# A change to a kernel

A Trainium2 kernel in Tile. Each change is traced through the code before it is run; then its result is given, and at the end why.

## The inputs

From the reference program:

~~~python
D_MODEL = 1024
BATCH = 1
SEQ = 1024
DEPTH = 1
DEC_BATCH = 8
DEC_SEQ = 1
PAST_LEN = 8192
PAGE_SIZE = 128
D_CONV = D_MODEL
CONV_A_W = 3
N_HEADS = 8
HEAD_K = 128
HEAD_V = 128
D_K = N_HEADS * HEAD_K
D_V = N_HEADS * HEAD_V
D_QKV = 2 * D_K + D_V
CONV_B_W = 4
CHUNK = 64
EPS = 1e-6
IN_SIZES = (D_CONV, D_CONV, D_CONV, D_CONV, D_QKV, D_V, N_HEADS, N_HEADS, D_MODEL, D_MODEL)
IN_COLS = sum(IN_SIZES)
kernel_name = "hybrid_shortconv_gdn_decode_step"
_drawn_inputs = setup_inputs
def setup_inputs(seed: int = 0) -> dict:
    key = jax.random.key(seed)
    ks = jax.random.split(key, 24)
    f32 = jnp.float32
    def nrm(k, shape, s):
        return jax.random.normal(k, shape, f32) * s
    dt = jnp.exp(jax.random.uniform(ks[14], (DEPTH, N_HEADS), f32, np.log(1e-3), np.log(1e-1)))
    dt_bias = dt + jnp.log(-jnp.expm1(-dt))
    return {
        "x_prompt": nrm(ks[0], (BATCH, SEQ, D_MODEL), 1.0),
        "x_sample": nrm(ks[1], (DEC_BATCH, DEC_SEQ, D_MODEL), 1.0),
        "c_prompt": nrm(ks[2], (BATCH, D_MODEL), 1.0),
        "c_sample": nrm(ks[3], (DEC_BATCH, D_MODEL), 1.0),
        "state_conv_a": nrm(ks[4], (DEPTH, DEC_BATCH, CONV_A_W - 1, D_CONV), 1.0),
        "state_conv_qkv": nrm(ks[5], (DEPTH, DEC_BATCH, CONV_B_W - 1, D_QKV), 1.0),
        "state_delta": nrm(ks[6], (DEPTH, DEC_BATCH, N_HEADS, HEAD_K, HEAD_V), 0.1),
        "ada_w": nrm(ks[7], (DEPTH, D_MODEL, 3 * D_MODEL), 0.5 * D_MODEL ** -0.5),
        "ada_b": nrm(ks[8], (DEPTH, 3 * D_MODEL), 0.01),
        "norm_pre": 1.0 + nrm(ks[9], (DEPTH, D_MODEL), 0.05),
        "w_in": nrm(ks[10], (DEPTH, D_MODEL, IN_COLS), D_MODEL ** -0.5),
        "conv_a_w": nrm(ks[11], (DEPTH, CONV_A_W, D_CONV), CONV_A_W ** -0.5),
        "conv_b_w": nrm(ks[12], (DEPTH, CONV_B_W, D_QKV), CONV_B_W ** -0.5),
        "a_log": jnp.log(jax.random.uniform(ks[13], (DEPTH, N_HEADS), f32, 1.0, 16.0)),
        "dt_bias": dt_bias,
        "onorm_w": 1.0 + nrm(ks[15], (DEPTH, HEAD_V), 0.05),
        "w_out_a": nrm(ks[16], (DEPTH, D_CONV, D_MODEL), D_CONV ** -0.5),
        "w_out_b": nrm(ks[17], (DEPTH, D_V, D_MODEL), D_V ** -0.5),
        "w_o": nrm(ks[18], (DEPTH, D_MODEL, D_MODEL), D_MODEL ** -0.5),
        "norm_post": 1.0 + nrm(ks[19], (DEPTH, D_MODEL), 0.05),
    }
def setup_inputs(seed=0):
    import zlib
    import numpy as np
    out = dict(_drawn_inputs(seed))
    spreads = {}
    factors = {'ada_b': 2.714, 'onorm_w': 6.181, 'norm_post': 3.626}
    for name, (base, spread) in spreads.items():
        noise = np.random.default_rng([zlib.crc32(name.encode()), seed]).standard_normal(out[name].shape)
        drawn = base * np.exp(spread * noise) if base else spread * noise
        out[name] = __import__('jax').numpy.asarray(drawn.astype(out[name].dtype))
    for name, factor in factors.items():
        out[name] = (out[name] * factor).astype(out[name].dtype)
    return out
~~~

## The kernel

This version passes the check below. Parts that the changes do not touch are left out, as marked.

~~~python
from contextlib import ExitStack
import concourse.bass as bass
import concourse.tile as tile
from concourse import mybir
from concourse.masks import make_identity
from concourse._compat import with_exitstack
F32 = mybir.dt.float32
F32R = mybir.dt.float32r
I32 = mybir.dt.int32
AF = mybir.ActivationFunctionType
ALU = mybir.AluOpType
PSUM = bass.MemoryType.PSUM
DRAM = bass.MemoryType.DRAM
P = 128
D = 1024
NK = 8
S = 1024
NB = 8
NT = S + NB
NH = 8
C = 128
NC = S // C
GW = 344
GROUPS = [(0, GW), (GW, GW), (2 * GW, GW)]
# ... lines 25 to 29 left out
COL_H, COL_C, COL_B, COL_Z, COL_Q, COL_K, COL_V = 0, 1024, 2048, 3072, 4096, 5120, 6144
COL_ZB, COL_BA, COL_GA, COL_GB = 7168, 8192, 8208, 9232
BIG = 1.0e30
NT4 = 6
DYN = 2048
HT = NT // 2
PW = HT // 2
NSL, NSR = 22, 7
SAME = 130.0
CROSS = 60.0
SLK = 450.0
SG = 3
RG = ((0, 344), (344, 344), (688, 336))
NAW = 8
NAH = 3
FG = (4, 1, 1, 1)
X_LEAD = 4
X_NEXT = 8
NGR = ((0, 5), (5, 9))
A_LEAD = 2
A_NEXT = 4
NDV = (0, 1, 2, 3, 4, 5, 6, 7)
HDV = ()
XDV = (0, 2, 4, 6)
WKS = (slice(0, 4), slice(4, 8))
CHV = ((0, 528), (528, 1056))
class Sched:
    def __init__(self):
        self.clk = dict.fromkeys(("V", "A", "PE", "GP", "SY", "DMA"), 0.0)
        self.cur = None
        self.chain = True
        self.table = None
        self.cold, self.run = True, 0.0
    def note(self, eng, cost, lat=0.0):
        if self.cur:
            ready = self.cur.t + (CROSS if self.cur.eng != eng else 0.0 if eng == "PE" else SAME)
        else:
            ready = self.clk["PE"] + CROSS if eng in "VA" else 0.0
        t = max(self.clk[eng], ready)
        if eng == "PE" and self.cold:
            if t > self.clk[eng] + 300.0:
                self.run = t
# ... lines 72 to 85 left out
        self.cur.t, self.cur.eng = max(self.cur.t, t), None
# ... lines 87 to 89 left out
        self.cur.t = max([self.cur.t] + [self.clk[e] for e in engs])
        self.cur.eng = None
# ... lines 92 to 138 left out
):
    nc = tc.nc
    sched = Sched()
    V, A, PE, GP, SY = (Paced(e, n, sched) for e, n in (
        (nc.vector, "V"), (nc.scalar, "A"), (nc.tensor, "PE"), (nc.gpsimd, "GP"), (nc.sync, "SY")))
    cpool = ctx.enter_context(tc.tile_pool(name="const", bufs=1, side="left"))
    wpool = ctx.enter_context(tc.tile_pool(name="weights", bufs=2, side="left"))
    dram = ctx.enter_context(tc.tile_pool(name="scratch", bufs=1, space=DRAM))
    psum = {}
    def ps_main():
        return psum["pm"].tile([P, 512], F32, tag="pm", name="pm_t")
    def ps_aux():
        return psum["pa"].tile([P, 512], F32, tag="pa", name="pa_t")
    def tt(out, a, b, op):
        V.tensor_tensor(out=out, in0=a, in1=b, op=op)
# ... lines 154 to 160 left out
    def store(out, in_):
        sched.loose()
        SY.dma_start(out=out, in_=in_)
        sched.loose(False)
    def act(out, in_, func, **kw):
        A.activation(out=out, in_=in_, func=func, **kw)
    def split(hi, lo, src):
        A.copy(out=hi, in_=src)
# ... lines 169 to 173 left out
        for _ in range(3):
# ... lines 175 to 193 left out
    GP.affine_select(out=triu, in_=ones, pattern=[[1, P]], compare_op=ALU.is_ge, fill=0.0, base=0,
                     channel_multiplier=-1)
    m_strict = cpool.tile([P, P], F32, name="m_strict")
    GP.memset(m_strict, 0.0)
    GP.affine_select(out=m_strict, in_=m_strict, pattern=[[-1, P]], compare_op=ALU.is_gt, fill=BIG, base=0,
                     channel_multiplier=1)
    m_causal = cpool.tile([P, P], F32, name="m_causal")
    GP.memset(m_causal, 0.0)
    GP.affine_select(out=m_causal, in_=m_causal, pattern=[[1, P]], compare_op=ALU.is_ge, fill=-BIG, base=0,
                     channel_multiplier=-1)
# ... lines 204 to 212 left out
    cP = cpool.tile([P, NK, 64], F32R, name="cP")
# ... lines 214 to 224 left out
    yB_s = cpool.tile([P, NH, NB], F32, name="yB_s")
    gsc = dram.tile([NC * NH, C], F32, name="gsc")
    smp = dram.tile([2, NB, NH], F32, name="smp")
    gatesc = dram.tile([9, D], F32, name="gatesc")
    sA = dram.tile([NH, NC, 4, 32, 32], F32, name="sA")
    sT = dram.tile([NH, NC, 4, 32, 32], F32, name="sT")
    gBsc = dram.tile([NK, P, NT], F32, name="gBsc")
# ... lines 232 to 237 stand in the diff
        PE.transpose(out, in_, ident[:n, :n])
    xpool = tc.alloc_tile_pool(name="xpool", bufs=1, side="right")
    xh = xpool.tile([P, NK, NT], F32R, name="xh")
    xl = xpool.tile([P, NK, NT], F32R, name="xl")
    tap_b = lambda t, w: vecs[:, 32 + w * 24 + t:33 + w * 24 + t]
    tap_a = lambda t, w: vecs2[:, w * 8 + t:w * 8 + t + 1]
    onorm = vecs2[:, 24:25]
    bg = []
    def startup(jobs):
        sp = tc.alloc_tile_pool(name="start", bufs=1, side="left")
        pb = tc.alloc_tile_pool(name="startp", bufs=1, space=PSUM)
# ... lines 249 to 251 left out
        cx = sp.tile([64, D], F32, name="cx")
        rows = sp.tile([P, P], F32, name="rows")
        rows2 = sp.tile([25, P], F32, name="rows2")
        hrow = sp.tile([P, D], F32, name="hrow")
        xs = [sp.tile([P, D], F32, name=f"xs{i}") for i in range(8)] + [cx[32:32 + NB]]
        xsT = sp.tile([P, NK, NB], F32, name="xsT")
        GP.memset(hrow, 0.0)
        V.memset(cP.bitcast(F32), 0.0)
        cT = sp.tile([P, NK, 64], F32, name="cT")
        GP.memset(cT, 0.0)
        SY.dma_start(out=cx[0:NB, :], in_=c_sample)
        SY.dma_start(out=cx[NB:9, :], in_=c_prompt)
        SY.dma_start(out=xs[8], in_=x_sample[:, 0, :])
        A.dma_start(out=rows[0:24, :], in_=ada_b[0].rearrange("(t p) -> t p", p=P))
        A.dma_start(out=rows[24:32, :], in_=norm_pre[0].rearrange("(t p) -> t p", p=P))
        A.dma_start(out=rows[32:128, :], in_=conv_b_w[0].rearrange("w (t p) -> (w t) p", p=P))
        A.dma_start(out=rows2[0:24, :], in_=conv_a_w[0].rearrange("w (t p) -> (w t) p", p=P))
        A.dma_start(out=rows2[24:25, :], in_=onorm_w)
# ... lines 270 to 276 left out
        def load_ada(i0, i1):
            for g, w, hf in units[i0:i1]:
                c0 = (D if w == 0 else 0) + 2 * g * P
                r_ = aw[g, w, hf] = sp.tile([P, 4, 256], F32, tag="aw", name="aw", bufs=NAW)
# ... lines 281 to 307 left out
        pt = bank(7)
# ... lines 309 to 311 left out
        A.copy(out=cP[:, :, 0:9], in_=cT[:, :, 0:9])
        tt(cP[:, :, 32:41], cT[:, :, 0:9], cP[:, :, 0:9].bitcast(F32), ALU.subtract)
        pt = bank(6)
# ... lines 315 to 326 left out
        def norm_gen():
# ... lines 328 to 331 left out
            for r0, r1 in NGR:
# ... lines 333 to 339 left out
                sr = ss[:, r0:r1]
# ... lines 341 to 363 left out
        parts = {}
        def split_gen():
            for g in range(4):
                for w, hf in ((0, 0), (0, 1), (1, 0), (1, 1)):
                    raw = aw[g, w, hf]
                    yield from until(("a", g, w, hf))
                    if 2 * w + hf < 4 - FG[g]:
                        yield
                        hi = sp.tile([P, 4, 256], F32R, tag="ahi", name="ahi", bufs=NAH)
                        lo = sp.tile([P, 4, 256], F32R, tag="alo", name="alo", bufs=NAH)
# ... lines 374 to 441 left out
        def mdl_gen():
            hx = {}
            for k in range(NK):
# ... lines 445 to 454 left out
                for half in range(2):
# ... lines 456 to 458 left out
                    src, a_, b_ = xb.pop((k, half)), s1[:, k, 8:9], sh[:, k, 8:9]
# ... lines 460 to 474 left out
        def main_gen():
            for k in range(NK):
# ... lines 477 to 480 left out
                _, hi, lo = wq[0]
                for ps, (g0, gn) in zip(acc, GROUPS):
                    gs = slice(g0, g0 + gn)
# ... lines 484 to 513 left out
        sched.cold = False
        return pb, acc
    def step(e):
        sched.cur = e
        sched.chain = True
# ... lines 519 to 523 left out
        sched.cur = None
        sched.chain = True
    def slot():
        for e in list(bg):
            if e.t + e.slk <= sched.clk["PE"]:
                step(e)
    def start(gen):
        bg.append(Strand(gen, sched.cur.t if sched.cur else sched.clk["PE"]))
    def finish(gen):
        for e in list(bg):
            while e in bg and e.gen is gen:
                step(e)
    def force(cond):
        n = 0
        while not cond():
            e = min(bg, key=lambda e: e.t)
            sched.clk["PE"] = max(sched.clk["PE"], e.t)
            for e in list(bg):
                if e.t <= sched.clk["PE"]:
                    t0 = e.t
                    step(e)
                    if e.t == t0:
                        e.t += 100.0
            n += 1
            assert n < 100000, "a strand never ends"
    def flag(*key):
        return lambda: flags.get(key)
    class Slots:
# ... lines 552 to 554 left out
        def extend(self, pool, tag, n, width):
            self.free += [(pool, f"{tag}{i}", width) for i in range(n)]
        def ready(self, n=1):
            return len(self.free) >= n
# ... lines 559 to 561 left out
        def get(self, name, w):
            i = min((i for i in self.free if i[2] >= w), key=lambda i: i[2])
            self.free.remove(i)
            t = i[0].tile([P, i[2]], F32, tag=i[1], name=name)
            v = t[:, :w]
            self.held[id(v)] = (i, v)
            return v
        def give(self, v):
            self.free.append(self.held.pop(id(v))[0])
    class Rows:
        def __init__(self, rows, part):
            self.rows, self.part = rows, part
        def __getitem__(self, i):
            return self.rows[i[1]][self.part][i[0], i[2]]
    def when(*conds):
        while not all(c() for c in conds):
            yield
    wq = {}
    def w_load(jobs, i):
        if i >= len(jobs):
            return
        w_ap, c0, n = jobs[i][0:3]
        raw = wpool.tile([P, NK, P], F32, tag="wraw", name="wraw", bufs=3)
        SY.dma_start(out=raw[:, :, :n], in_=w_ap[0, :, c0:c0 + n].rearrange("(k p) c -> p k c", p=P))
        wq[i] = [raw, None, None]
    def w_split(jobs, i, lo):
        if i >= len(jobs):
            return
        e, n = wq[i], jobs[i][2]
        if not lo:
            e[1] = wpool.tile([P, NK, P], F32R, tag="whi", name="whi", bufs=2)
            for ks in WKS:
                A.copy(out=e[1][:, ks, :n], in_=e[0][:, ks, :n])
        else:
            e[2] = wpool.tile([P, NK, P], F32R, tag="wlo", name="wlo", bufs=2)
            for ks in WKS:
                tt(e[2][:, ks, :n], e[0][:, ks, :n], e[1][:, ks, :n].bitcast(F32), ALU.subtract)
    def run(jobs, first, stop):
        for i in range(first, stop):
            w_ap, c0, n, src, before, evac, after = jobs[i]
            if before:
                before()
            if i + 2 < stop:
                w_load(jobs, i + 2)
            _, hi, lo = wq.pop(i)
            rh, rl = src()
            for gi, (g0, gn) in enumerate(GROUPS):
                ps = ps_main()
                for k in range(NK):
                    if isinstance(rh, Rows):
                        force(lambda: k in rh.rows)
                    PE.matmul(ps[:n, :gn], lhsT=hi[:, k, :n], rhs=rh[:, k, g0:g0 + gn], start=k == 0, stop=False)
                    PE.matmul(ps[:n, :gn], lhsT=hi[:, k, :n], rhs=rl[:, k, g0:g0 + gn], start=False, stop=False)
                    PE.matmul(ps[:n, :gn], lhsT=lo[:, k, :n], rhs=rh[:, k, g0:g0 + gn], start=False,
                              stop=k == NK - 1)
                    if k < NK - 1:
                        slot()
                    if gi == 1 and k in (1, 4) and i + 1 < stop:
                        w_split(jobs, i + 1, k == 4)
                evac(gi, g0, gn, ps)
                if gi == 2 and after:
                    after()
                slot()
# ... lines 625 to 627 left out
    jobs = []
# ... lines 629 to 632 left out
        pt = ps_aux()
# ... lines 634 to 643 left out
        SY.dma_start(out=al, in_=a_log.to_broadcast([P, NH]))
        SY.dma_start(out=db, in_=dt_bias.to_broadcast([P, NH]))
# ... lines 646 to 667 left out
        pt = ps_aux()
# ... lines 669 to 680 left out
        pt = ps_aux()
# ... lines 682 to 684 left out
        SY.dma_start(out=gsc, in_=gcr)
        act(u[:NB, 0, :], xg[:NB, 8, :], AF.Exp)
        SY.dma_start(out=smp[0], in_=u[:NB, 0, :])
        SY.dma_start(out=smp[1], in_=beta[:NB, 8, :])
        SY.dma_start(out=gbs.rearrange("p a b h -> p (a b h)"),
                     in_=smp.rearrange("a b h -> (a b h)").unsqueeze(0).to_broadcast([P, 2 * NB * NH]))
        flags["ba"] = True
    flags = {}
# ... lines 693 to 732 left out
        SY.dma_start(out=gcB, in_=gsc.rearrange("(c h) i -> h c i", h=NH)[h].unsqueeze(0).to_broadcast([P, NC, C]))
# ... lines 734 to 750 left out
        st.update(gcB=gcB, DB=DB, DA=DA)
    junk = lambda: bp.tile([P, C], F32, tag="junk", name="junk", bufs=1)
    def delta_gen(h, st):
# ... lines 754 to 764 left out
        for src, sq in ((0, ssk), (1, ssq)):
# ... lines 766 to 791 left out
        for half in range(2):
# ... lines 793 to 799 left out
            for c2 in (2 * half, 2 * half + 1):
                pt = ps_aux().rearrange("p (c n) -> p c n", c=2)
                for i in range(2):
                    cs = slice((2 * c2 + i) * C - half * 512, (2 * c2 + i + 1) * C - half * 512)
# ... lines 804 to 826 left out
        SY.dma_start(out=Tt, in_=sA[h].rearrange("c b r j -> (c b) r j"))
        t_at, sched.cur.t = sched.cur.t, t_kk
        vp = bp.tile([P, NC, C], F32, tag="vp", name="vp", bufs=2)
        for half in range(2):
# ... lines 831 to 845 left out
        sched.cur.t = max(sched.cur.t, t_at)
# ... lines 847 to 858 left out
        SY.dma_start(out=sT[h].rearrange("c b r j -> (c b) r j"), in_=Tt)
# ... lines 860 to 862 left out
        SY.dma_start(out=Tn, in_=sT[h].rearrange("c b r j -> (b r) c j"))
# ... lines 864 to 876 left out
        for p in range(2):
            b1 = slice(64 * p, 64 * p + 32)
            b2 = slice(64 * p + 32, 64 * p + 64)
# ... lines 880 to 884 left out
        for p in (0, 1):
            b1 = slice(64 * p, 64 * p + 32)
            b2 = slice(64 * p + 32, 64 * p + 64)
# ... lines 888 to 901 left out
        pt = ps_aux().rearrange("p (c j) -> p c j", j=64)
        for c in range(NC):
            PE.matmul(pt[0:64, c, :], lhsT=DB[64:128, c, 0:64], rhs=U[64:128, c, 64:128], start=True, stop=True)
        A.copy(out=Qs[0:64], in_=pt[0:64])
        flags[("inv", h)] = True
        yield
        pt = ps_aux().rearrange("p (c j) -> p c j", j=64)
        for c in range(NC):
            PE.matmul(pt[0:64, c, :], lhsT=T11[:, c, :], rhs=Qs[0:64, c, :], start=True, stop=True)
        A.copy(out=U[0:64, :, 64:128], in_=pt[0:64])
# ... lines 912 to 918 left out
        for c in range(NC):
            cs = slice(c * C, (c + 1) * C)
# ... lines 921 to 962 left out
        yb = on_
        for half in range(2):
# ... lines 965 to 976 left out
        st = {}
# ... lines 978 to 999 left out
        st = {}
# ... lines 1001 to 1009 left out
        st = {}
# ... lines 1011 to 1060 left out
    def sample_gen(h):
# ... lines 1062 to 1066 left out
        SY.dma_start(out=s0, in_=state_delta[0, :, h].rearrange("b d e -> d b e"))
        kk, qq = qs_s[:, h, :, 0], qs_s[:, h, :, 1]
# ... lines 1069 to 1073 left out
        pt = ps_aux()
# ... lines 1075 to 1084 left out
        tt(ks, kk, rk_, ALU.mult)
# ... lines 1086 to 1091 left out
        pq = ps_aux()
# ... lines 1093 to 1096 left out
        pqv = pq[:, 0:2 * NB].rearrange("p (n t) -> p n t", t=2)
        r, t_ = sm("r"), sm("t")
        o_ = os_all[:, h, :]
        tt(r, pqv[:, :, 0], fk, ALU.mult)
        tt(r, v_s[:, h, :], r, ALU.subtract)
        tt(r, r, be_, ALU.mult)
        tt(o_, pqv[:, :, 1], fq, ALU.mult)
# ... lines 1104 to 1110 stand in the diff
        rT = bp.tile([NB, P], F32, tag="sm_rT", name="sm_rT")
        V.tensor_copy(out=rT, in_=pt[:NB, 0:P])
        SY.dma_start(out=rsc[h], in_=rT)
        rB = rB_.rearrange("p (b e) -> p b e", e=C)
        SY.dma_start(out=rB, in_=rsc[h].unsqueeze(0).to_broadcast([P, NB, C]))
        yield
        for b in range(NB):
# ... lines 1118 to 1121 left out
        store(n_delta_s[0, :, h].rearrange("b d e -> d b e"), s0)
        T4.give(s0_)
        T4.give(rB_)
        flags["smp", h] = True
    def sample_norm_gen():
        while not flags.get(("smp", NH - 1)):
# ... lines 1128 to 1133 left out
        pt = ps_aux()
# ... lines 1135 to 1139 left out
        store(yBsc[:, :, S:NT].rearrange("h p n -> p h n"), yB_s)
    def conv_state_gen(branch):
        if branch == "b":
            SY.dma_start(out=n_conv_qkv_s[0, :, 0:2, :], in_=state_conv_qkv[0, :, 1:3, :])
            which = (last_q, 11, 24, n_conv_qkv_p, n_conv_qkv_s, 2)
        else:
            SY.dma_start(out=n_conv_a_s[0, :, 0, :], in_=state_conv_a[0, :, 1, :])
            which = (last_a, 10, NK, n_conv_a_p, n_conv_a_s, 1)
        for src, n, nt, o_p, o_s, row in (which,):
            for t0 in range(0, nt, 4):
                pt = ps_aux()
                for t in range(4):
                    transpose(pt[:n, t * P:(t + 1) * P], src[:, t0 + t, :])
                while not T4.ready():
                    yield
                lq = T4.get("lq", 512)
                A.copy(out=lq[:n], in_=pt[:n, :])
                cs = slice(t0 * P, (t0 + 4) * P)
                store(o_p[0, 0, :, cs], lq[0:n - NB, :])
                store(o_s[0, :, row, cs], lq[n - NB:n, :])
                T4.give(lq)
                yield
    def rowgate_gen():
        for c0, n in RG:
            pt = ps_aux()
            for k in range(NK):
                yield from when(lambda: T4.ready(2))
                r_, v_ = T4.get("rg_r", NT), T4.get("rg", NT)
                raw, hi, lo = r_[:, 0:n], v_[:, 0:n].bitcast(F32R), v_[:, GW:GW + n].bitcast(F32R)
                SY.dma_start(out=raw, in_=ada_w[0, k * P:(k + 1) * P, 2 * D + c0:2 * D + c0 + n])
                yield
                A.copy(out=hi, in_=raw)
                yield
                tt(lo, raw, hi.bitcast(F32), ALU.subtract)
                yield
                PE.matmul(pt[:64, 0:n], lhsT=cP[:, k, :], rhs=hi, start=k == 0, stop=False)
                PE.matmul(pt[:64, 0:n], lhsT=cP[:, k, :], rhs=lo, start=False, stop=k == NK - 1)
                T4.give(v_)
                T4.give(r_)
            yield from when(lambda: T4.ready())
            v_ = T4.get("rg_g", NT)
            g, ab, npw = (v_[:9, i * GW:i * GW + n] for i in range(3))
            SY.dma_start(out=ab, in_=ada_b[:, 2 * D + c0:2 * D + c0 + n].to_broadcast([9, n]))
            SY.dma_start(out=npw, in_=norm_post[:, c0:c0 + n].to_broadcast([9, n]))
            yield
            A.copy(out=g, in_=pt[32:41, 0:n])
            tt(g, g, pt[0:9, 0:n], ALU.add)
            tt(g, g, ab, ALU.add)
            tt(g, g, npw, ALU.mult)
# ... lines 1189 to 1194 stand in the diff
    gates = [(COL_GB, t, gBsc) for t in range(NK)] + [(COL_GA, t, gAsc) for t in range(NK)]
    for h in range(NH):
        i0 = len(jobs)
        st_h = head_jobs(h)
        if h:
            hook(i0, lambda h=h: start(sample_gen(h - 1)))
        for g in gates[2 * h:2 * h + 2]:
            gate_job(*g)
        zb_job(h, st_h)
    iga = len(jobs)
    pools = {}
    T = {}
    for t in range(SG):
        branch_a_jobs(t)
    hook(iga, lambda: (start(sample_gen(NH - 1)), start(sample_norm_gen()), start(conv_state_gen("b"))))
    unit = [-2]
    made, blocks = {}, {}
    PROD = ("P1", "P2", "P6", "P7", "P4", "P5", "P3")
    ACOL = (COL_H, COL_C, COL_B, COL_Z)
# ... lines 1214 to 1261 stand in the diff
        def halves(b, k, v):
            if k % 2 == 0:
                yield from when(lambda: T4.ready(2))
                out[b].append((T4.get("thi", NT), T4.get("tlo", NT)))
            hi, lo = (part(v_, k).bitcast(F32R) for v_ in out[b][-1])
            A.copy(out=hi, in_=v)
            yield
            tt(lo, v, hi.bitcast(F32), ALU.subtract)
            if k == 3:
                blocks[b] = [v_ for p_ in zip(*out[b]) for v_ in p_]
            yield
        for k in range(4):
            yield from when(lambda: T4.ready(3))
            a, b = fa[k], fb[k] = T4.get("qa", NT), T4.get("qb", NT)
            if k % 2 == 0:
                t1[k // 2] = T4.get("q1", NT)
# ... lines 1278 to 1281 left out
            t_ = part(t1[k // 2], k)
            tt(t_, a[:, HT:NT], a[:, 0:HT], ALU.subtract)
            tt(a[:, HT:NT], b[:, HT:NT], a[:, HT:NT], ALU.subtract)
            yield
            tt(b[:, HT:NT], b[:, HT:NT], t_, ALU.subtract)
# ... lines 1287 to 1289 left out
        for b, src in (("T3", fa), ("T4", fb)):
# ... lines 1291 to 1294 left out
        for i in range(2):
            hi, lo = (x_[:, 2 * i:2 * i + 2, HT:NT] for x_ in (xh, xl))
# ... lines 1297 to 1303 left out
    def operand(p, k, half):
        o = half * PW
        if p in ("P6", "P7", "P4"):
            parts = blocks[{"P6": "T2", "P7": "T3", "P4": "T4"}[p]]
            o += (k % 2) * HT
            return [parts[2 * i + k // 2][:, o:o + PW].bitcast(F32R) for i in range(2)]
        k0, o0 = {"P1": (0, 0), "P2": (4, 0), "P5": (0, HT), "P3": (4, HT)}[p]
        return [x_[:, k0 + k, o0 + o:o0 + o + PW] for x_ in (xh, xl)]
    def finish_group(t, tiles):
# ... lines 1313 to 1317 left out
        V.tensor_copy(out=last_a[:, t, 2:10], in_=c[:, S:NT])
        hv = hist_a[:, t, :].rearrange("p (b w) -> p b w", w=2)
        yield
        for w in (1, 0):
            d = 2 - w
            stt(h[:, d:S], c[:, 0:S - d], tap_a(t, w), h[:, d:S], ALU.mult, ALU.add)
            stt(h[:, S:NT], hv[:, :, w], tap_a(t, w), h[:, S:NT], ALU.mult, ALU.add)
            yield
        T4.give(c)
        tt(h, h, b, ALU.mult)
        T4.give(b)
        act(z, z, AF.Silu)
        yield
        tt(h, h, z, ALU.mult)
        store(yAsc[t], h)
# ... lines 1333 to 1356 stand in the diff
                        ps = banks[4 * (n % 2) + 2 * q + half]
                        for k in range(4):
                            xh_, xl_ = operand(p, k, half)
                            PE.matmul(ps[:, :PW], lhsT=whi[:, 4 * q + k, :], rhs=xh_, start=k == 0, stop=False)
                            PE.matmul(ps[:, :PW], lhsT=whi[:, 4 * q + k, :], rhs=xl_, start=False, stop=False)
# ... lines 1362 to 1383 stand in the diff
        T4.extend(alloc("m", "left"), "sl", NSL, NT)
        raw = {}
        for g in (weight_load(raw), weight_gen(raw), block_gen()):
            start(g)
    def products_next():
        unit[0] = -1
    isp = len(jobs)
    hook(isp - 3, to_products)
    hook(isp - 1, products_next)
    def load_rows(key, ysc):
        for k in range(NK):
            yield from when(lambda: T4.ready(3))
            raw, hi, lo = (T4.get(n_, NT) for n_ in ("yraw", "yhi", "ylo"))
            SY.dma_start(out=raw, in_=ysc[k])
            yield
            A.copy(out=hi.bitcast(F32R), in_=raw)
            yield
            tt(lo.bitcast(F32R), raw, hi, ALU.subtract)
            T4.give(raw)
# ... lines 1403 to 1409 stand in the diff
    def sig_gen(dst, src):
        SY.dma_start(out=dst, in_=src)
        yield
        act(dst, dst, AF.Sigmoid)
    sigs = {}
# ... lines 1415 to 1438 stand in the diff
            raw, lo, hi = (T4.get(n_, D) for n_ in ("wor", "wol", "woh"))
            SY.dma_start(out=raw, in_=w_o[0, t * P:(t + 1) * P, :])
            yield
            A.copy(out=hi.bitcast(F32R), in_=raw)
            yield
            tt(lo.bitcast(F32R), raw, hi, ALU.subtract)
            T["wo", t] = (hi.bitcast(F32R), lo.bitcast(F32R))
            T4.give(raw)
            yield
    ioa = len(jobs)
    for t in range(NK):
# ... lines 1450 to 1458 stand in the diff
            tt(T["mrg"][:, t, gs], T["mrg"][:, t, gs], sg[:, gs], ALU.add)
            if gi == 2:
                T4.give(sg)
        jobs.append((w_out_a, t * P, P, lambda: [Rows(rows["ya"], i) for i in range(2)], oa_before, oa_evac,
                     (lambda: drop_rows("ya")) if t == NK - 1 else None))
    hook(ioa + 1, lambda: start(wo_gen()))
    pb, acc = startup(jobs)
    T4 = Slots(alloc("t4", "left"), "t4", NT4, CY)
    bp = tc.alloc_tile_pool(name="bpool", bufs=1, side="left")
    raws = [bp.tile([P, CW], F32, name=f"raw{i}") for i in range(2)]
    for r_ in raws:
        GP.memset(r_[:, 0:3], 0.0)
    U = bp.tile([P, NC, C], F32, name="U")
    T11 = bp.tile([64, NC, 64], F32, name="T11")
    GP.memset(U, 0.0)
    GP.memset(T11, 0.0)
    for gi, (g0, gn) in enumerate(GROUPS):
        jobs[0][5](gi, g0, gn, acc[gi])
    pb.release()
    psum["pa"] = tc.alloc_tile_pool(name="pa", bufs=4, space=PSUM)
    psum["pm"] = tc.alloc_tile_pool(name="pm", bufs=4, space=PSUM)
    jobs[0][6]()
    wb_ = T4.get("wbh", NK * 48)
    wbh = wb_.rearrange("p (k n) -> p k n", n=48).bitcast(F32R)
    V.memset(wbh.bitcast(F32), 0.0)
    A.copy(out=wbh[:, :, 0:16], in_=wba)
    tt(wbh[:, :, 32:48], wba, wbh[:, :, 0:16].bitcast(F32), ALU.subtract)
    ba_ = T4.get("ba", NT)
    ba = ba_[:48]
    wq.pop(0)
    w_load(jobs, 2)
    for g0, gn in GROUPS:
        ps = ps_main()
        for k in range(NK):
            PE.matmul(ps[:48, :gn], lhsT=wbh[:, k, :], rhs=xh[:, k, g0:g0 + gn], start=k == 0, stop=False)
            PE.matmul(ps[:48, :gn], lhsT=wbh[:, k, :], rhs=xl[:, k, g0:g0 + gn], start=False, stop=k == NK - 1)
            slot()
        A.copy(out=ba[:, g0:g0 + gn], in_=ps[:48, :gn])
    T4.give(wb_)
# ... lines 1498 to 1505 stand in the diff
    SY.dma_start(out=gtp, in_=gatesc[NB:9, :].to_broadcast([P, D]))
    SY.dma_start(out=gts, in_=gatesc[0:NB, :])
    order = [8] + list(range(8))
    pre = {}
    def prep(j):
        i = order[j]
        n = P if i < 8 else NB
        xr = S_.get("xr", D)
        SY.dma_start(out=xr[:n], in_=x_prompt[0, i * P:(i + 1) * P, :] if i < 8 else x_sample[:, 0, :])
        if i == 8:
            held = []
            mh = ml = cP[:, :, 0:40]
            for ks in (slice(0, 7), slice(7, 8)):
                split(cP[:, ks, 0:NB], cP[:, ks, 32:40], mrg[:, ks, S:NT])
        else:
            held = [S_.get("mh", D), S_.get("ml", D)]
            mh, ml = (v.bitcast(F32R).rearrange("p (k c) -> p k c", c=P) for v in held)
            split(mh[:, :, :n], ml[:, :, :n], mrg[:, :, i * P:i * P + n])
        pre[j] = (i, n, xr, mh, ml, held + [xr])
    prep(0)
    for j in range(9):
        i, n, xr, mh, ml, held = pre.pop(j)
        po = [ps_main(), ps_main()]
# ... lines 1529 to 1533 left out
        for half in range(2):
# ... lines 1535 to 1544 left out
            if i == 8:
                lo_ = sq_[:NB, 512:1024]
# ... lines 1547 to 1560 left out
        for half in range(2):
# ... lines 1562 to 1580 left out
def kernel(**inputs):
# ... lines 1582 to 1586 left out
    for name in _INS:
        a = _np.ascontiguousarray(inputs[name])
        arrays[f"in_{name}_dram"] = a
        args.append(nc.dram_tensor(f"in_{name}_dram", a.shape, mybir.dt.from_np(a.dtype), kind="ExternalInput").ap())
    for i, shape in enumerate(_OUTS):
        args.append(nc.dram_tensor(f"out_{i}_dram", shape, F32, kind="ExternalOutput").ap())
# ... lines 1593 to 1596 left out
~~~

## The check

Each version is built for the chip and then run in the instruction-level simulator with its race detector on. The run must end, and the outputs must be finite and agree with the reference within bounds. A version can fail by a data race, a semaphore race, a deadlock, NaN or inf, wrong values, a read of memory that it has not written, or a refusal by the build. The simulator fills memory that was never written with NaN and refuses most reads of bytes that still belong to an earlier tile. Tile gives a tile its slot at its first write; tiles of one tag take their slots in the order in which the code first writes them, while other ready work may be reordered; a deadlock over slots is found when the kernel is built. The race detector takes semaphore waits and drains, with what follows from them, as order. Queue order serves between TensorE's matmuls and transposes, except in the row-tile case below; on another engine it does not order a compute instruction's write after an earlier compute instruction's read, whatever the distance. It also counts as data races, when nothing orders them, two engines on one PSUM bank and 32-partition quadrant, reads included; two matmuls from different row tiles of one tiling mode into one bank and quadrant; and two Pool instructions in which different Q7 cores both read or both write the same 16 partitions, the cores being counted from each operand's start partition. A wait on an engine's compute instruction covers its earlier compute instructions. Most reads of SBUF or PSUM bytes last written under another tensor's name are refused, padding included.

## Change 1, to the kernel above

~~~diff
--- before.py
+++ after.py
@@ -232,6 +232,7 @@
     gAsc = dram.tile([NK, P, NT], F32, name="gAsc")
     yAsc = dram.tile([NK, P, NT], F32, name="yAsc")
     yBsc = dram.tile([NH, P, NT], F32, name="yBsc")
+    txs = dram.tile([2, 2, 4, P, NT], F32R, name="txs")
     rsc = dram.tile([NH, NB, P], F32, name="rsc")
     def transpose(out, in_):
         n = in_.shape[0]
@@ -1104,7 +1105,7 @@
         tt(t_, qk, r, ALU.mult)
         tt(o_, o_, t_, ALU.add)
         yield
-        sched.cur.t += 1500.0
+        sched.cur.t += 4000.0
         yield
         pt = ps_aux()
         transpose(pt[:NB, 0:P], r)
@@ -1189,6 +1190,7 @@
             store(gatesc[:, c0:c0 + n], g)
             T4.give(v_)
             yield
+        flags["rg"] = True
     def hook(i, f):
         w_ap, c0, n, src, before, evac, after = jobs[i]
         jobs[i] = (w_ap, c0, n, src, (lambda: (before() if before else None, f())), evac, after)
@@ -1214,48 +1216,104 @@
     def alloc(key, side):
         pools[key] = tc.alloc_tile_pool(name=key, bufs=1, side=side)
         return pools[key]
+    UNITS = [(t, p, 0) for t in range(SG, NK) for p in PROD] + [("B", p, g) for p in PROD for g in range(2)]
     def weight_load(raw):
-        for t in range(SG, NK):
+        for key in list(range(SG, NK)) + ["B"]:
+            w, n = (w_out_b, 2) if key == "B" else (w_in, 1)
             for odd, half in ((0, 0), (0, 1), (1, 0), (1, 1)):
-                yield from when(lambda: len(raw) < 5, lambda: T4.ready())
-                v = T4.get("wr", D)
-                for q in range(2):
-                    c0 = ACOL[2 * q + odd] + t * P
-                    SY.dma_start(out=v[:, q * 512:(q + 1) * 512].rearrange("p (k c) -> p k c", c=P),
-                                 in_=w_in[0, half * 512:(half + 1) * 512, c0:c0 + P].rearrange("(k p) c -> p k c", p=P))
-                raw[t, odd, half] = v
-                yield
+                for g in range(n):
+                    yield from when(lambda: len(raw) < 4 * n, lambda: T4.ready())
+                    v = T4.get("wr", D)
+                    for q in range(2):
+                        c0 = (4 * g + 2 * q + odd) * P if n == 2 else ACOL[2 * q + odd] + key * P
+                        SY.dma_start(out=v[:, q * 512:(q + 1) * 512].rearrange("p (k c) -> p k c", c=P),
+                                     in_=w[0, half * 512:(half + 1) * 512, c0:c0 + P]
+                                     .rearrange("(k p) c -> p k c", p=P))
+                    raw[key, odd, half, g] = v
+                    yield
     def weight_gen(raw):
-        n = 0
-        def drop(i):
-            T4.give(raw.pop(i))
-        for t in range(SG, NK):
-            a11, a12, a21, a22 = ((t, o, hf) for o in range(2) for hf in range(2))
-            for p in PROD:
-                src = {"P1": a11, "P2": a12, "P6": a11, "P7": a21, "P4": a22, "P5": None, "P3": a12}[p]
-                yield from when(lambda: unit[0] >= n - 1, lambda: src is None or src in raw)
-                hi_ = wpool.tile([P, NK, P], F32R, tag="whi", name="whi", bufs=2)
-                lo_ = wpool.tile([P, NK, P], F32R, tag="wlo", name="wlo", bufs=2)
-                hi, lo = (v.rearrange("p k c -> p (k c)") for v in (hi_, lo_))
-                v = raw[src] if src else sum_
-                A.copy(out=hi, in_=v)
-                yield
-                tt(lo, v, hi.bitcast(F32), ALU.subtract)
-                made[t, p] = (hi_, lo_)
-                n += 1
-                yield
-                if p == "P2":
-                    yield from when(lambda: a22 in raw and a21 in raw)
-                    s_ = wpool.tile([P, NK, P], F32, tag="wraw", name="wsum", bufs=3)
-                    sum_ = s_.rearrange("p k c -> p (k c)")
-                    tt(sum_, raw[a21], raw[a22], ALU.add)
+        sums = {}
+        for n, (key, p, g) in enumerate(UNITS):
+            a11, a12, a21, a22 = ((key, o, hf, g) for o in range(2) for hf in range(2))
+            src = {"P1": a11, "P2": a12, "P6": a11, "P7": a21, "P4": a22, "P5": None, "P3": a12}[p]
+            yield from when(lambda: unit[0] >= n - 1, lambda: src is None or src in raw)
+            hi_ = wpool.tile([P, NK, P], F32R, tag="whi", name="whi", bufs=2)
+            lo_ = wpool.tile([P, NK, P], F32R, tag="wlo", name="wlo", bufs=2)
+            hi, lo = (v.rearrange("p k c -> p (k c)") for v in (hi_, lo_))
+            v = raw[src] if src else sums.pop(g)
+            A.copy(out=hi, in_=v)
+            yield
+            tt(lo, v, hi.bitcast(F32), ALU.subtract)
+            made[key, p, g] = (hi_, lo_)
+            yield
+            if p == "P2":
+                yield from when(lambda: a22 in raw and a21 in raw)
+                s_ = wpool.tile([P, NK, P], F32, tag="wraw", name="wsum", bufs=3)
+                s_ = sums[g] = s_.rearrange("p k c -> p (k c)")
+                tt(s_, raw[a21], raw[a22], ALU.add)
+                yield
+                tt(raw[a21], raw[a11], raw[a21], ALU.subtract)
+                tt(raw[a11], s_, raw[a11], ALU.subtract)
+                yield
+                tt(raw[a12], raw[a12], raw[a11], ALU.subtract)
+            elif p in ("P6", "P7", "P4", "P3"):
+                T4.give(raw.pop(src))
+    def park_gen():
+        for k in range(4):
+            yield from when(lambda: T4.ready(2))
+            a, b = T4.get("pa_", NT), T4.get("pb_", NT)
+            SY.dma_start(out=a, in_=yBsc[k])
+            SY.dma_start(out=b, in_=yBsc[4 + k])
+            yield
+            a1, a2, b1, b2 = a[:, 0:HT], a[:, HT:NT], b[:, 0:HT], b[:, HT:NT]
+            tt(a1, a2, a1, ALU.subtract)
+            tt(a2, b2, a2, ALU.subtract)
+            yield
+            tt(b2, b2, a1, ALU.subtract)
+            tt(b1, b1, b2, ALU.subtract)
+            yield
+            for r, v in enumerate((a, b)):
+                yield from when(lambda: T4.ready(2))
+                hi, lo = T4.get("phi", NT), T4.get("plo", NT)
+                A.copy(out=hi.bitcast(F32R), in_=v)
+                yield
+                tt(lo.bitcast(F32R), v, hi, ALU.subtract)
+                T4.give(v)
+                store(txs[r, 0, k].bitcast(F32), hi)
+                store(txs[r, 1, k].bitcast(F32), lo)
+                T4.give(hi)
+                T4.give(lo)
+                yield
+        parked.append(True)
+    parked = []
+    yblk = {}
+    def yblock_gen():
+        lo_half, hi_half = slice(0, HT), slice(HT, NT)
+        pairs = lambda v: v.rearrange("p (k n) -> p k n", k=2)
+        for p in PROD:
+            yield from when(lambda: len(yblk) < 3)
+            yblk[p] = parts = []
+            for kk in (0, 2):
+                if p in ("P1", "P2", "P3"):
+                    yield from when(lambda: T4.ready(3))
+                    raw, hi, lo = (T4.get(n_, NT) for n_ in ("yraw", "thi", "tlo"))
+                    k0 = kk if p == "P1" else 4 + kk
+                    SY.dma_start(out=pairs(raw), in_=yBsc[k0:k0 + 2, :, hi_half if p == "P3" else lo_half]
+                                 .rearrange("k p n -> p k n"))
                     yield
-                    tt(raw[a21], raw[a11], raw[a21], ALU.subtract)
-                    tt(raw[a11], sum_, raw[a11], ALU.subtract)
+                    A.copy(out=hi.bitcast(F32R), in_=raw)
                     yield
-                    tt(raw[a12], raw[a12], raw[a11], ALU.subtract)
-                elif p in ("P6", "P7", "P4", "P3"):
-                    drop(src)
+                    tt(lo.bitcast(F32R), raw, hi, ALU.subtract)
+                    T4.give(raw)
+                else:
+                    yield from when(lambda: T4.ready(2), lambda: parked)
+                    hi, lo = T4.get("thi", NT), T4.get("tlo", NT)
+                    r, cs = {"P6": (1, hi_half), "P7": (0, hi_half), "P4": (1, lo_half), "P5": (0, lo_half)}[p]
+                    for part, v in enumerate((hi, lo)):
+                        GP.dma_start(out=pairs(v).bitcast(F32R),
+                                     in_=txs[r, part, kk:kk + 2, :, cs].rearrange("k p n -> p k n"))
+                parts.append((hi, lo))
+                yield
     def block_gen():
         part = lambda v, k: v[:, (k % 2) * HT:(k % 2) * HT + HT]
         fa, fb, t1, out = {}, {}, {}, {b: [] for b in ("T2", "T3", "T4")}
@@ -1333,24 +1391,18 @@
         T4.give(z)
         T4.give(h)
     def products():
+        start(park_gen())
         banks = [ps_main() for _ in range(4)] + [ps_aux() for _ in range(4)]
         n = 0
         for t in range(SG, NK):
             tiles = [T4.take("acc", NT) for _ in range(4)]
             for p in PROD:
                 blk = {"P6": "T2", "P7": "T3", "P4": "T4", "P5": "T1"}.get(p)
-                force(lambda: (t, p) in made and (blk is None or blk in blocks))
+                force(lambda: (t, p, 0) in made and (blk is None or blk in blocks))
                 unit[0] += 1
-                whi, wlo = made.pop((t, p))
-                if t == NK - 1:
-                    if p == "P6":
-                        start(load_rows("yb", yBsc))
-                    elif p == "P5":
-                        w_load(jobs, iob)
-                        w_load(jobs, iob + 1)
-                    elif p == "P3":
-                        w_split(jobs, iob, False)
-                        w_split(jobs, iob, True)
+                whi, wlo = made.pop((t, p, 0))
+                if t == NK - 1 and p == "P6":
+                    start(yblock_gen())
                 for q in range(2):
                     ta, tb = tiles[2 * q:2 * q + 2]
                     for half in range(2):
@@ -1362,22 +1414,75 @@
                             PE.matmul(ps[:, :PW], lhsT=wlo[:, 4 * q + k, :], rhs=xh_, start=False, stop=k == 3)
                             if k < 3:
                                 slot()
-                        c1, c2 = (slice(o + half * PW, o + half * PW + PW) for o in (0, HT))
-                        C11, C12, C21, C22 = ta[:, c1], ta[:, c2], tb[:, c1], tb[:, c2]
-                        v = ps[:, :PW]
-                        if p == "P1":
-                            A.copy(out=C11, in_=v)
-                            A.copy(out=C12, in_=v)
-                        for out, in_ in {"P1": (), "P2": ((C11, C11),), "P6": ((C12, C12),), "P7": ((C22, C12),),
-                                         "P4": ((C21, C22),), "P5": ((C22, C22), (C12, C12)),
-                                         "P3": ((C12, C12),)}[p]:
-                            tt(out, v, in_, ALU.add)
+                        evacuate(p, ps[:, :PW], ta, tb, half)
                         slot()
                 n += 1
                 if t == NK - 1 and p in ("P6", "P7", "P4"):
                     for v in blocks.pop(blk):
                         T4.give(v)
             start(finish_group(t, tiles))
+    def evacuate(p, v, ta, tb, half):
+        c1, c2 = (slice(o + half * PW, o + half * PW + PW) for o in (0, HT))
+        C11, C12, C21, C22 = ta[:, c1], ta[:, c2], tb[:, c1], tb[:, c2]
+        if p == "P1":
+            A.copy(out=C11, in_=v)
+            A.copy(out=C12, in_=v)
+        for out, in_ in {"P1": (), "P2": ((C11, C11),), "P6": ((C12, C12),), "P7": ((C22, C12),),
+                         "P4": ((C21, C22),), "P5": ((C22, C22), (C12, C12)), "P3": ((C12, C12),)}[p]:
+            tt(out, v, in_, ALU.add)
+    gated = {}
+    def gate_gen(t):
+        yield from when(lambda: T4.ready())
+        sg = T4.get("sg", NT)
+        SY.dma_start(out=sg, in_=gBsc[t])
+        yield
+        act(sg, sg, AF.Sigmoid)
+        yield
+        tt(T["mrg"][:, t, :], T["mrg"][:, t, :], sg, ALU.mult)
+        T4.give(sg)
+    def gate_start(t):
+        gated[t] = gate_gen(t)
+        start(gated[t])
+    def products_b():
+        xpool.release()
+        mrg = T["mrg"] = alloc("mrg", "right").tile([P, NK, NT], F32, name="mrg")
+        T4.extend(alloc("m2", "right"), "sr", NSR, NT)
+        banks = [ps_main() for _ in range(4)] + [ps_aux() for _ in range(4)]
+        for p in PROD:
+            for g in range(2):
+                force(lambda: ("B", p, g) in made and len(yblk.get(p, ())) == 2)
+                unit[0] += 1
+                whi, wlo = made.pop(("B", p, g))
+                if p == "P2" and g:
+                    start(conv_state_gen("a"))
+                    start(rowgate_gen())
+                elif p == "P4" and g:
+                    start(load_rows("ya", yAsc))
+                elif p == "P3" and not g:
+                    w_load(jobs, ioa)
+                    w_load(jobs, ioa + 1)
+                elif p == "P3":
+                    w_split(jobs, ioa, False)
+                    w_split(jobs, ioa, True)
+                for q in range(2):
+                    i = 2 * g + q
+                    for half in range(2):
+                        ps = banks[2 * i + half]
+                        for k in range(4):
+                            o = (k % 2) * HT + half * PW
+                            xh_, xl_ = (v[:, o:o + PW].bitcast(F32R) for v in yblk[p][k // 2])
+                            PE.matmul(ps[:, :PW], lhsT=whi[:, 4 * q + k, :], rhs=xh_, start=k == 0, stop=False)
+                            PE.matmul(ps[:, :PW], lhsT=whi[:, 4 * q + k, :], rhs=xl_, start=False, stop=False)
+                            PE.matmul(ps[:, :PW], lhsT=wlo[:, 4 * q + k, :], rhs=xh_, start=False, stop=k == 3)
+                            if k < 3:
+                                slot()
+                        evacuate(p, ps[:, :PW], mrg[:, 2 * i], mrg[:, 2 * i + 1], half)
+                        slot()
+                    if p in ("P5", "P3"):
+                        gate_start(2 * i + (p == "P5"))
+            for hl in yblk.pop(p):
+                for v in hl:
+                    T4.give(v)
     def to_products():
         drain_bg()
         bp.release()
@@ -1403,7 +1508,7 @@
             rows[key][k] = (hi.bitcast(F32R), lo.bitcast(F32R))
             held[key] += [hi, lo]
             yield
-    rows, held = {"ya": {}, "yb": {}}, {"ya": [], "yb": []}
+    rows, held = {"ya": {}}, {"ya": []}
     def drop_rows(key):
         for v in held[key]:
             T4.give(v)
@@ -1415,24 +1520,6 @@
     def sig_start(key, dst, src):
         sigs[key] = sig_gen(dst, src)
         start(sigs[key])
-    def to_out_b():
-        xpool.release()
-        T["mrg"] = alloc("mrg", "right").tile([P, NK, NT], F32, name="mrg")
-        T4.extend(alloc("m2", "right"), "sr", NSR, NT)
-        start(rowgate_gen())
-        start(conv_state_gen("a"))
-    iob = len(jobs)
-    for t in range(NK):
-        def ob_evac(gi, g0, gn, ps, t=t):
-            finish(sigs[t])
-            gs = slice(g0, g0 + gn)
-            tt(T["mrg"][:, t, gs], ps[:, :gn], T["mrg"][:, t, gs], ALU.mult)
-        jobs.append((w_out_b, t * P, P, lambda: [Rows(rows["yb"], i) for i in range(2)], None, ob_evac,
-                     (lambda: drop_rows("yb")) if t == NK - 1 else None))
-    hook(iob, to_out_b)
-    for t in range(NK):
-        hook(iob + t, lambda t=t: sig_start(t, T["mrg"][:, t, :], gBsc[t]))
-    hook(iob + 2, lambda: start(load_rows("ya", yAsc)))
     def wo_gen():
         for t in range(NK):
             yield from when(lambda: T4.ready(3))
@@ -1450,9 +1537,10 @@
         st = {}
         def oa_before(t=t, st=st):
             st["sg"] = T4.take("sg", NT)
-            sig_start(NK + t, st["sg"], gAsc[t])
+            sig_start(t, st["sg"], gAsc[t])
         def oa_evac(gi, g0, gn, ps, t=t, st=st):
-            finish(sigs[NK + t])
+            finish(sigs[t])
+            finish(gated[t])
             gs = slice(g0, g0 + gn)
             sg = st["sg"]
             tt(sg[:, gs], ps[:, :gn], sg[:, gs], ALU.mult)
@@ -1498,8 +1586,9 @@
     start(ba_gen())
     run(jobs, 1, isp)
     products()
-    run(jobs, isp, len(jobs))
-    force(lambda: all(("wo", t) in T for t in range(NK)))
+    products_b()
+    run(jobs, ioa, len(jobs))
+    force(lambda: flags.get("rg") and all(("wo", t) in T for t in range(NK)))
     mrg, S_ = T["mrg"], T4
     tp = tc.alloc_tile_pool(name="tail", bufs=2, side="right")
     gtp, gts = S_.get("gtp", D), S_.get("gts", D)[:NB]
~~~

### Trace

1. The diff, in order.
 - DRAM tile `txs` [2,2,4,128,1032] F32R is added.
 - The pacing clock in `sample_gen` rises from 1500 to 4000. `rowgate_gen` sets `flags["rg"]`.
 - `UNITS` lists 35 branch-A units and 14 "B" units. `weight_load` and `weight_gen` serve both, through T4 slots and tags whi, wlo and wraw.
 - `park_gen` and `yblock_gen` are new: T4 slots, yBsc, `txs`, and DMAs on GP.
 - `products` starts the two generators. Its evacuation moves into `evacuate`.
 - `gate_gen` and `products_b` are new: xpool released, mrg and m2 allocated, eight PSUM banks, and starts of `conv_state_gen("a")`, `rowgate_gen` and `load_rows("ya")`.
 - The out-B jobs are removed. `oa_evac` also finishes `gated[t]`. The closing force waits for "rg".

2. Is the fast-product algebra right? `weight_gen` forms S1=a21+a22, a21:=a11-a21, a11:=S1-a11, a12:=a12-a11. `park_gen` forms a1=B12-B11 (T1), a2=B22-B12 (T3), b2=B22-T1 (T2), b1=B21-T2. The reads match: P6 (1, hi)=T2, P7 (0, hi)=T3, P4 (1, lo)=B21-T2, P5 (0, lo)=T1. P1, P2 and P3 take B11, B21 and B22. `evacuate` gives C11=P1+P2, C12=P1+P6+P5+P3, C22=P1+P6+P7+P5, and C21=C22 before P5 plus P4. The sign of T4 is already folded into b1, so the sum holds.

3. Are the weight columns right? For g=1, q=1, odd=1, c0=(4+2+1)*128=896, block 7. The output is `mrg[:, 2*i+1]` with i=3, also 7. For g=0, q=0 it is block 0. K half 1 takes rows 512 to 1023, and its operand is heads 4 to 7. They agree.

4. Can the raw limit starve a group? At one t, four raws are held. P6, P7, P4 and P3 each give one back, and P2 of the next t needs all four of that t, which fit after P3. For "B" the limit is 8, exactly 4 per g. The two `sums` tiles use two of three wraw slots and are consumed before `w_load(jobs, ioa)` at P3. whi has two slots: the split of job `ioa` at P3 g=1 takes the slot of P3 g=0, whose matmuls were already written. No circular wait here.

5. Are the new DMAs legal and ordered? `store(txs[r, 0, k].bitcast(F32), hi)` is F32 to F32. The read back has destination `pairs(v).bitcast(F32R)` and is issued on GP. The Trainium skill's "DMA: Bandwidth & Descriptors" says a float32r destination always casts and that casting belongs to the GpSimd path, which this uses. `yield from when(..., lambda: parked)` places the reads after the stores in the code, and the dependency on the DRAM tile supplies the wait. yBsc is final, since `drain_bg()` ran at isp-3. Each half is 516 columns, two of them filling 1032.

6. Are gates multiplied too early? `gate_start(2*i+1)` follows P5, when C21 and C22 are complete; `gate_start(2*i)` follows P3. `oa_evac` finishes `gated[t]` before adding. Closed.

7. PSUM in `products_b`: `banks = [ps_main() for _ in range(4)] + [ps_aux() for _ in range(4)]`. Both pools have `bufs=4`, so all eight banks are taken. The use is `ps = banks[2 * i + half]` with i=2g+q: g=0 uses 0 to 3 (pm), g=1 uses 4 to 7 (pa). First trip P1: banks 4 to 7 are first written in P1 g=1. Middle trip P6: written again. Last trip P3 g=1: written and read a final time. The same four pa tiles therefore live from P1 g=1 to the end of P3 g=1.

8. Does anything else ask for pa meanwhile? At `if p == "P2" and g:` come `start(conv_state_gen("a"))` and `start(rowgate_gen())`. Both begin with `pt = ps_aux()`, a fifth and sixth pa tile. Their strands are stepped by `slot()` inside the matmul loops, so transposes and gate matmuls into `pt` are written while banks 4 to 7 still have five products to serve (P6, P7, P4, P5, P3). Their first writes cannot get a slot until one of banks 4 to 7 has had its last access, in P3 g=1. In the old code these generators started at `iob`, when the product banks had seen their last use and jobs used only pm.

9. Could the blocked work simply be postponed? Other ready work may overtake it, so a cycle needs something P3 depends on to stand behind it. `lq` is an SBUF T4 tile whose first write is `A.copy(out=lq[:n], in_=pt[:n, :])`, blocked behind the transposes; it is then given back in Python. `rowgate_gen` does the same each k: it gets `rg_r` and `rg`, whose last reads are matmuls into the blocked `pt`, then `T4.give(v_)` and `T4.give(r_)`. `Slots.give` appends to the free list and `get` takes the first of the narrowest fit, so these tags come round again. Tiles of one tag are first written in code order, so a later tile on such a tag waits for the blocked one.

10. Who gets those tags? `yblock_gen` holds at most three blocks, so with P2, P6 and P7 present, P4 can be fetched only after P2 g=1 pops its block, after the two starts. P4, P5 and P3 then get 4+4+6 tiles (P3's raw twice). There are 6+22+7=35 slots. Weights can hold 8 and y blocks 12, leaving about 15, less up to 4 still in a finishing group. conv takes 2 and rowgate 2 per k, for up to 24 rounds, while a product's two units carry 96 matmuls of 258 columns. By the P3 block, P4 and P5 have taken 8, conv 2 and several rowgate rounds 2 each, so the list has about turned over and returned tags are drawn.

11. The cycle: P5 or P3 operand tile waits for its tag's earlier `rg` or `lq` tile; that waits for matmuls or transposes into `pt`; `pt` waits for a release among banks 4 to 7; that release waits for P3 g=1 matmuls, which need the operand. The exact rotation depends on pacing constants in lines left out, so the hit is very likely rather than proved.

12. Remaining: mrg and m2 replace xpool on the right as before. `load_rows("ya")` holds 16 slots, and the rest can still finish by Python's count. That count does not see PSUM, so the Python assertion need not fire; the build's slot allocation does. No other fault appeared. The forecast is that the build meets a slot deadlock from `ps_aux()` requested while all four pa tiles stay live.

Verdict before the run: it deadlocks (chance of passing: 17 in 100).

### Result

The version deadlocked.

~~~text
DeadlockException: Deadlock detected!
Tile wraw_14067 (needed by I-14068, InstDMACopy from kernel.py::102) is waiting for a slot of tag 'wraw' (without tag= or offset=, a tile's tag is its name) of pool 'weights' (bufs=3); all of that tag's slots are held by wraw_14065, wsum_13320, wsum_13415.
Tile rg_r_13788 (needed by I-13790, InstDMACopy from kernel.py::102) is waiting for a slot of tag 'sr2' of pool 'm2' (bufs=1); all of that tag's slots are held by rg_13410.
Tile yraw_13820 (needed by I-13823, InstDMACopy from kernel.py::102) is waiting for a slot of tag 'sl1' of pool 'm' (bufs=1); all of that tag's slots are held by rg_13504.
Tile thi_13841 (needed by I-13843, InstDMACopy from kernel.py::102) is waiting for a slot of tag 'sl3' of pool 'm' (bufs=1); all of that tag's slots are held by rg_13555.
Tile pa_t_13399 (needed by I-13400, InstMatmult from kernel.py::102) is waiting for a slot of tag 'pa' of pool 'pa' (bufs=4); all of that tag's slots are held by pa_t_13185, pa_t_13186, pa_t_13187, pa_t_13188.
Tile yraw_14172 (needed by I-14175, InstDMACopy from kernel.py::102) is waiting for a slot of tag 'sl6' of pool 'm' (bufs=1); all of that tag's slots are held by tlo_13761.
Tile yraw_14060 (needed by I-14063, InstDMACopy from kernel.py::102) is waiting for a slot of tag 'sl16' of pool 'm' (bufs=1); all of that tag's slots are held by tlo_13677.
Tile xr_15172 (needed by I-15173, InstDMACopy from kernel.py::102) is waiting for a slot of tag 'sl5' of pool 'm' (bufs=1); all of that tag's slots are held by yhi_13898.
Tile yraw_14260 (needed by I-14263, InstDMACopy from kernel.py::102) is waiting for a slot of tag 'sl19' of pool 'm' (bufs=1); all of that tag's slots are held by sg_14108.
Tile sg_14143 (needed by I-14144, InstDMACopy from kernel.py::102) is waiting for a slot of tag 'sl18' of pool 'm' (bufs=1); all of that tag's slots are held by sg_13926.
[cut]
~~~

## Trying a fix

Steps 7, 8 and 11 found it: pa_t_13399 is the extra `ps_aux()` tile; pa_t_13185 to pa_t_13188 fill the four slots as banks 4 to 7. The printed rg, rg_r and sl/sr waits fit step 9. Both starts must follow the last P3 evacuation; no other printed strand asks for pa there.

~~~diff
--- before.py
+++ after.py
@@ -1454,8 +1454,5 @@
                 unit[0] += 1
                 whi, wlo = made.pop(("B", p, g))
-                if p == "P2" and g:
-                    start(conv_state_gen("a"))
-                    start(rowgate_gen())
-                elif p == "P4" and g:
+                if p == "P4" and g:
                     start(load_rows("ya", yAsc))
                 elif p == "P3" and not g:
@@ -1484,4 +1481,6 @@
                 for v in hl:
                     T4.give(v)
+        start(conv_state_gen("a"))
+        start(rowgate_gen())
     def to_products():
         drain_bg()
~~~

All accesses to the product banks now precede the first conv or gate write to pa, so the cycle is gone, and the out-A jobs print only pm tiles. The strands now share 35 slots with 16 ya tiles, up to 16 wo tiles and one gate. That leaves two, enough for a rowgate round, and dropping ya frees more. The closing force waits for "rg". Hidden faults in the parked-data path or in left-out lines remain the main risk. Chance of passing: 77 in 100.

The patched version passed the check.

The pass confirms that the build deadlock is gone and that no second fault shows in the check; the patched version was not run on a chip. The patch cures the fault and gives up the overlap of both generators with the products from P2 on. "Both starts must follow the last P3 evacuation" is too strong: product banks that left two pa slots free would also break this cycle, an alternative no run tested.

## Why change 1 failed

The rule, which the build's message shows, is that when all of its tag's slots are held, a tile waits for its first write until a holder of its tag is released; `T4.give` in Python releases no such slot. Before the change both generators were started by `to_out_b` at `iob`, when the product banks had had their last use and the jobs drew only `ps_main`.

On a chip. The build stops while the instructions are being ordered, so no program exists and nothing reaches a chip.

The trace in hindsight. The forecast of a deadlock was right, and by the real cause. Steps 7 and 8 decided it, and steps 9 to 11 closed the circle.

One count in step 8 is false: "still have five products to serve (P6, P7, P4, P5, P3)". The starts stand before the matmuls of P2 with g=1, so banks 4 to 7 still have six products to serve. Step 8 also says that both generators begin with `pt = ps_aux()`; `conv_state_gen("a")` first issues a DMA, which needs no pa tile.

Step 9 is false about `rg_r`: its last read is `tt(lo, raw, hi.bitcast(F32), ALU.subtract)`. Only the `rg` tile, which holds `hi` and `lo`, is read by the matmuls into `pt`. The conclusion stands.

Step 10's counts recompute: 6+22+7=35 slots, 24 rounds, and 96 matmuls per product. Its timing of the tag rotation rested on pacing lines left out. The message settles that doubt: `thi_13841`, a product operand that a DMA fills, waits on a tag that `rg_13555` holds. The patched version passed with only the two starts moved, so the other waits printed, wraw among them, needed no cure of their own.

To carry over. When a change starts background generators inside a loop that keeps every slot of a PSUM tag live, check whether they ask for that tag, and whether the SBUF slots they give back in Python are drawn again by operands the loop still needs.
